# A change to a kernel

A Trainium2 kernel in raw Bass. Each change is traced through the code before it is run; then its result is given, and at the end why.

## The inputs

From the reference program:

~~~python
D_MODEL = 1024
BATCH = 1
SEQ = 256
DEPTH = 1
PLE_DIM = 256
MLA_HEADS = 8
QK_NOPE_DIM = 64
QK_ROPE_DIM = 32
V_HEAD_DIM = 64
Q_LORA_RANK = 384
KV_LORA_RANK = 256
ROPE_THETA = 10000.0
Q_BLOCK = 128
CONV_CHANNELS = 512
CONV_WIDTH = 31
MLA_WIDTH = MLA_HEADS * V_HEAD_DIM
D_MIX = MLA_WIDTH + CONV_CHANNELS
IN_PROJ_DIM = Q_LORA_RANK + KV_LORA_RANK + QK_ROPE_DIM + 2 * CONV_CHANNELS
D_FF = 2816
FFN_CONV_WIDTH = 3
NORM_EPS = 1e-6
DEPTH_2 = 2
CHUNK = 64
N_META = 16
DIFF_HEADS = 4
DIFF_HEAD_DIM = 64
DIFF_V_DIM = 2 * DIFF_HEAD_DIM
FOX_HEADS = 8
FOX_HEAD_DIM = 64
DIFF_QK_W = DIFF_HEADS * 2 * DIFF_HEAD_DIM
DIFF_V_W = DIFF_HEADS * DIFF_V_DIM
FOX_W = FOX_HEADS * FOX_HEAD_DIM
EVEN_IN_W = 2 * DIFF_QK_W + DIFF_V_W + 3 * FOX_W + FOX_HEADS
EVEN_MIX_W = DIFF_V_W + FOX_W
RET_HEADS = 4
RET_QK_DIM = D_MODEL // RET_HEADS
RET_V_DIM = 2 * RET_QK_DIM
RET_QK_W = RET_HEADS * RET_QK_DIM
RET_V_W = RET_HEADS * RET_V_DIM
RET_IN_W = 2 * RET_QK_W + 2 * RET_V_W
def setup_inputs(seed=0):
    out = dict(first_inputs(seed))
    for name, value in second_inputs(seed + 1).items():
        if name != "x":
            out[name + "_2"] = value
    return out
def setup_inputs(seed=0):
    import zlib
    import numpy as np
    out = dict(_drawn_inputs(seed))
    spreads = {}
    factors = {'g_q_a': 4.571,
     'g_kv_a': 3.035,
     'conv_b': 3.192,
     'conv_ln_b': 17.382,
     'ffn_dw_b': 8.0,
     'g_ple': 3.215,
     'diff_lambda_2': 5.55,
     'diff_subln_g_2': 35.53,
     'conv_ln_g': 2.726}
    for name, (base, spread) in spreads.items():
        noise = np.random.default_rng([zlib.crc32(name.encode()), seed]).standard_normal(out[name].shape)
        drawn = base * np.exp(spread * noise) if base else spread * noise
        out[name] = __import__('jax').numpy.asarray(drawn.astype(out[name].dtype))
    for name, factor in factors.items():
        out[name] = (out[name] * factor).astype(out[name].dtype)
    return out
~~~

## The kernel

This version passes the check below. Parts that the changes do not touch are left out, as marked.

~~~python
from contextlib import ExitStack
import numpy as np
import concourse.bass as bass
from concourse import mybir
F32 = mybir.dt.float32
F32R = mybir.dt.float32r
I32 = mybir.dt.int32
ALU = mybir.AluOpType
ACT = mybir.ActivationFunctionType
AX = mybir.AxisListType
P = 128
D = 1024
KD = D // P
N1 = 256
META = 16
N2 = N1 + META
HEADS, NOPE, ROPE, VDIM = 8, 64, 32, 64
# ... lines 18 to 24 left out
RH, RQK, RV = 4, 256, 512
CHUNK = 64
# ... lines 27 to 29 left out
SC1 = QHEAD ** -0.5
SC2 = 64 ** -0.5
NEG = -1.0e30
TOK = [(0, 80), (80, 128), (208, 64)]
# ... lines 34 to 40 stand in the diff
CHUNK_END = []
_p = _e = 0
for _name, _nc, _np in STAGES:
    C0[_name], P0[_name], E0[_name], PER[_name] = len(CHUNK_END), _p, _e, max(1, _nc // _np)
    _n = max(_nc, _np)
# ... lines 46 to 51 stand in the diff
def starts(rows):
    at, out = 0, {}
    for name, n in rows:
        out[name] = at
        at += n
    return out, at
R1AT, R1N = starts(ROWS1)
R2AT, R2N = starts(ROWS2)
UNITS = [(t, True, h, m) for t in (2, 1, 0) for h in range(4) for m in range(2)] + \
# ... lines 61 to 72 stand in the diff
    def up(self, by=1):
        self.n = self.n + by
        return self.n
def wait(eng, sem, value):
    if not isinstance(value, int) or value > 0:
        eng.wait_ge(sem, value)
def repeat(eng, turns, body):
    body(0)
    with eng.Fori(1, turns) as i:
        body(i)
def is_first(i):
    return isinstance(i, int) and i == 0
def at(i, n=1):
    return bass.ds(i, n)
def build(nc, a, out):
    with ExitStack() as ctx:
# ... lines 89 to 100 left out
        e_mem = sb("e_mem", [P, KD * N1])
        e = e_mem[:, :].rearrange("p (k n) -> p k n", k=KD)
        rw = e_mem[:, 0:4 * N2].rearrange("p (k n) -> p k n", k=4)
        sq = sb("sq", [P, 2, N2])
# ... lines 105 to 111 left out
        ta = sb("ta", [P, 2, N2])
        tb = sb("tb", [P, 2, N2])
        b_col = sb("b_col", [P, 4])
        ra = sb("ra", [P, 4, N2])
        fa = sb("fa", [P, 4, N2])
        ident = sb("ident", [P, P])
# ... lines 118 to 131 left out
        class Arena:
            def __init__(self):
                self.at = arena0
            def __call__(self, name, shape, dt=F32):
                size = 4 * int(np.prod(shape[1:]))
                t = nc.alloc_sbuf_tensor_at(name, shape, dt, offset=self.at)
                self.at += 32 * ((size + 31) // 32)
                return t
        m1 = Arena()
# ... lines 141 to 168 left out
        f1 = Arena()
        fh = f1("fh", [P, FT2, N2], F32R)
        fl = f1("fl", [P, FT2, N2], F32R)
        xr_at = f1.at
        xrh = f1("xrh", [P, KD, N2 + 2], F32R)
        xrl = f1("xrl", [P, KD, N2 + 2], F32R)
        gt = nc.alloc_sbuf_tensor_at("gt", [P, 2, 2 + N1], F32, offset=xr_at)
        e1 = Arena()
        qs = e1("qs", [P, 16, N2], F32R)
        ks = e1("ks", [P, 16, N2], F32R)
        ql = nc.alloc_sbuf_tensor_at("ql", [P, KD, N2], F32R, offset=y_at)
        ve = e1("ve", [P, 3, 1024])
        fg = e1("fg", [8, 4, N2])
        fgs = e1("fgs", [104, N2], F32R)
# ... lines 183 to 193 stand in the diff
        r2_at = r1.at
        rv = r1("rv", [P, 3, RH * RV])
        rs = r1("rs", [P, 2, 3, N2])
        rsq = r1("rsq", [P, 2, N2])
        r_rstd = r1("r_rstd", [P, N2])
        decay = r1("decay", [P, 4, 3, N2])
        r2 = Arena()
        r2.at = r2_at
# ... lines 202 to 208 stand in the diff
        ps = [ctx.enter_context(nc.psum_tensor(f"ps{b}", [P, 512], F32)) for b in range(8)]
        raw_landed = [sem("raw_landed0"), sem("raw_landed1")]
        w_hi_ready, w_lo_ready = sem("w_hi_ready"), sem("w_lo_ready")
        mm_done = sem("mm_done")
# ... lines 213 to 228 left out
        u_s_done, u_max, u_exp, u_alone, u_pn, u_t_done, u_pT, u_pv, u_ohi, u_o = (sem(n) for n in ("u_s_done", "u_max", "u_exp", "u_alone", "u_pn", "u_t_done", "u_pT", "u_pv", "u_ohi", "u_o"))
        gv_scaled, t0_ready, t1_ready, taps_ready, ge_ready, f_mul, f_hi, f_ready = (sem(n) for n in ("gv_scaled", "t0_ready", "t1_ready", "taps_ready", "ge_ready", "f_mul", "f_hi", "f_ready"))
        sig_ready = sem("sig_ready")
        qk_hi, q_twice, qk_ready, ve_ready, fb_done, fz_ready, fl_ready = (sem(n) for n in ("qk_hi", "q_twice", "qk_ready", "ve_ready", "fb_done", "fz_ready", "fl_ready"))
        sel_ready, cum_ready, cum_hi, cum_lo = (sem(n) for n in ("sel_ready", "cum_ready", "cum_hi", "cum_lo"))
        lam_sum, lam_exp, lam_one, lam_done, lam_ready = (sem(n) for n in ("lam_sum", "lam_exp", "lam_one", "lam_done", "lam_ready"))
        oasq_ready, oastat, oarstd, oan, oa_hi, oa_lo, gain_ready, u_inv = (sem(n) for n in ("oasq_ready", "oastat", "oarstd", "oan", "oa_hi", "oa_lo", "gain_ready", "u_inv"))
        relu_ready = sem("relu_ready")
        rqk_ready, rv_ready, rs_done, rs_ready, ro_done, ro_ready, rsq_ready, rstat, r_rstd_ready, ron_ready = (sem(n) for n in ("rqk_ready", "rv_ready", "rs_done", "rs_ready", "ro_done", "ro_ready", "rsq_ready", "rstat", "r_rstd_ready", "ron_ready"))
# ... lines 238 to 243 left out
        def f32(ap):
            return ap.bitcast(F32)
# ... lines 246 to 248 left out
        X_A, X_QKV, X_FFN, X_PLE, X_B, X_LN0, X_LN1, X_RET, X_LN2 = 0, 8, 13, 21, 29, 37, 45, 53, 61
        ALL, LAST = slice(0, N2), slice(META, N2)
# ... lines 251 to 255 left out
        def _(sp):
# ... lines 257 to 268 left out
            def columns(c, slot, w, kt, col, n=256):
                half = (kt + 1) // 2
                d, s = view(slot, kt, n), rows(w, kt)[:, :, at(col, n)]
                load(c, slot, (d[:, 0:half], s[:, 0:half]), (d[:, half:kt], s[:, half:kt]))
            def loop(name, count, w, kt):
                c = C0[name]
                def turn(i):
                    for u in range(2):
                        columns(c + 2 * i + u, (c + u) % 2, w, kt, 256 * (2 * i + u))
                repeat(sp, count // 2, turn)
            def deep(name, w, depth):
# ... lines 280 to 282 left out
                def turn(i):
                    for u in range(2):
                        for j, kt in enumerate(kts):
                            k = n * u + j
                            columns(c + 2 * n * i + k, (c + k) % 2, w[8 * j * P:(8 * j + kt) * P, :], kt, 256 * (2 * i + u))
# ... lines 288 to 315 left out
            columns(C0["ple"], C0["ple"] % 2, a["w_ple_proj"][0], 2, 0, D)
            def gate_up(i):
                for u in range(2):
                    c = C0["gate_up"] + u
                    d, col = view(c % 2, KD, 256), at(P * (2 * i + u), P)
                    load(c + 2 * i, c % 2, (d[:, :, 0:P], rows(a["w_ffn_gate"][0], KD)[:, :, col]),
                         (d[:, :, P:2 * P], rows(a["w_ffn_up"][0], KD)[:, :, col]))
            repeat(sp, FT // 2, gate_up)
# ... lines 324 to 334 stand in the diff
            deep("ffn_down0", a["ffn_w2_2"][0], FT2)
            rw = a["ret_w_in_2"][0]
            loop("ret_qk", 8, rw[:, 0:2048], KD)
            loop("ret_v", 8, rw[:, 2048:4096], KD)
            loop("ret_g", 8, rw[:, 4096:6144], KD)
# ... lines 340 to 342 left out
            for n in range(4):
                half, t = n // 2, n % 2
# ... lines 345 to 349 left out
        def _(pool):
# ... lines 351 to 360 left out
            def sums(n, values=None, cols=slice(0, N1)):
                for k in range(KD):
                    pool.wait_ge(sq_ready, KD * n + k + 1)
                    if k == 0:
                        wait(pool, stat_ready, n)
# ... lines 366 to 438 left out
                def turn(i):
                    for u in range(4):
                        m = 4 * i + u
                        pool.wait_ge(relu_ready, base - FT + m + 1)
                        pool.wait_ge(f_ready, base + m - 3)
                        nc.gpsimd.tensor_tensor(fa[:, u, cols], ra[:, u, cols], ra[:, u, cols], ALU.mult).then_inc(f_mul, 1)
                        if u % 2 == 1 and not (is_first(i) and u == 1):
                            for back in (3, 2):
                                low(m - back, (u - back) % 4)
# ... lines 448 to 465 left out
        def _(act):
# ... lines 467 to 476 left out
            def split_at(c):
                if c < CHUNKS:
                    split_hi(c % 2, c // 2, CHUNK_END[c - 2] if c >= 2 else 0)
            def split_in(name, i, per, k):
                c = C0[name] + 2 + k
                split_hi(c % 2, c // 2 + per // 2 * i, CHUNK_END[c - 2] + per * i)
# ... lines 483 to 658 left out
            for k in range(KD):
                act.wait_ge(h_ready, k + 1)
                A(xh[:, k, 0:N1], h[:, k, META:], ACT.Copy).then_inc(xh_ready, 1)
            nc.scalar.preload_act_table(ACT.Sigmoid)
            for j in range(4):
                p = P0["ple_gate"] + j
                act.wait_ge(mm_done, E0["ple_gate"] + j + 1)
                for m in range(2):
                    k = 2 * j + m
                    wait(act, h_ready, KD + k - 3 if k >= 4 else 0)
                    ins = A(ra[:, k % 4, 0:N1], ps[2 * (p % 2) + m][:, 0:N1], ACT.Sigmoid)
                    ins.then_inc(sig_ready, 1)
                split_at(C0["ple_gate"] + j + 2)
                for m in range(2):
# ... lines 673 to 690 stand in the diff
            link(A(fg[:, 2, :], fg[:, 1, :], ACT.Exp, scale=-1.0))
            A(fg[:, 3, :], fg[:, 2, :], ACT.Ln, bias=eps[0:8, 2:3]).then_inc(fl_ready, 1)
            act.wait_ge(cum_ready, 1)
            act.wait_ge(sel_ready, 3)
            for r0 in (0, 64):
# ... lines 696 to 703 stand in the diff
                    act.wait_ge(u_max, i + 1)
                    if i >= P2:
                        if i - P2 in ORDER:
                            act.wait_ge(u_t_done, ORDER[i - P2] + 1)
                        else:
                            act.wait_ge(u_pn, ORDER[i - P2 + 1] + 1)
                    A(p2[0:n, i % P2, 0:w], s2[0:n, i % 2, 0:w], ACT.Exp, bias=small[0:n, i, 1:2], scale=-1.0,
                      accum_out=small[0:n, i, 2:3]).then_inc(u_exp, 1)
                if i >= T_LAG and i - T_LAG in ORDER:
                    t, diff, hd, m = UNITS[i - T_LAG]
                    o = ORDER[i - T_LAG]
                    nq = TOK[t][1]
                    act.wait_ge(u_t_done, o + 1)
# ... lines 717 to 723 stand in the diff
                    o = ORDER[i - V_LAG]
# ... lines 725 to 731 stand in the diff
                        A(xh[:, 4 + hd // 2, q0:q0 + nq], ps[2 + g % 2][:, 0:nq], ACT.Copy).then_inc(u_ohi, 1)
            def diff_norm(n):
                if n in (0, 2, 4, 6):
                    hd = n // 2
                    act.wait_ge(u_ohi, 12)
                    A(oasq[:, hd, :], oa[:, hd, :], ACT.Square).then_inc(oasq_ready, 1)
                if n - 2 in (0, 2, 4, 6):
                    hd = (n - 2) // 2
                    act.wait_ge(oastat, hd + 1)
                    wait(act, oarstd, hd)
                    link(A(lnv[:, :], ps[1][:, 0:N2], ACT.Ln, bias=eps[:, 0:1], scale=1.0 / P))
                    A(oasq[:, hd, :], lnv[:, :], ACT.Exp, scale=-0.5).then_inc(oarstd, 1)
                if n - 5 in (0, 2, 4, 6):
# ... lines 745 to 766 stand in the diff
                            act.wait_ge(tile_ready, TILES[n] + k + 1)
                            A(xrh[:, k, cols], y[:, k, cols], ACT.Copy, scale=c1("ln_g_2", KD * j + k)).then_inc(xh_ready, 1)
                    for k in (2 * i, 2 * i + 1):
                        squares(n, k, y[:, k, cols], cols)
                    split_at(C0[name] + per * i + per - 1 + 2)
            def ffn_up(name, base, j, cols):
                def turn(i):
                    for u in range(2):
                        split_in(name, i, 2, u)
                        if u == 0 and is_first(i):
                            layer_stats(S_LN + j, j, cols)
                        for m in range(2):
                            t = 4 * i + 2 * u + m
                            act.wait_ge(raw_ready, base - FT + (16 if j else 0) + t + 1)
                            A(ra[:, 2 * u + m, cols], rw[:, 2 * u + m, cols], ACT.Relu, bias=b_col[:, 2 * u + m:2 * u + m + 1]).then_inc(relu_ready, 1)
                        if not (is_first(i) and u == 0):
                            for m in range(2):
                                high(4 * i + 2 * u + m - 2, 2 - 2 * u + m)
                    layer_apply(j, i, cols)
                def high(t, slot):
                    act.wait_ge(f_mul, base + t + 1)
                    A(fh[:, at(t), cols], fa[:, slot, cols], ACT.Copy).then_inc(f_hi, 1)
# ... lines 789 to 794 left out
            for c in range(8):
# ... lines 796 to 799 left out
                for m in range(2):
                    slot = 2 * (c % 2) + m
# ... lines 802 to 841 left out
        def _(dve):
# ... lines 843 to 852 left out
            def split_at(c):
                if c < CHUNKS:
                    split_lo(c, c % 2)
            def split_in(name, i, per, k):
                c = C0[name] + 2 + k
                split_lo(c + per * i, c % 2)
# ... lines 859 to 1048 left out
            def gate_up(i):
# ... lines 1050 to 1084 left out
            def residual(n, name, per, j, x0, cols):
                def columns(i):
                    if i > 0:
                        return
                    if j < 3:
                        dve.wait_ge(gb_hi, j + 1)
                        for c, gain in enumerate(("ln_g_2", "ln_b_2")):
                            r0 = R1AT[gain] + KD * j
                            V.tensor_tensor(xrl[:, :, N2 + c], col1[:, r0:r0 + KD], f32(xrh[:, :, N2 + c]), ALU.subtract)
                    if j > 0:
                        dve.wait_ge(hn_ready, KD * j)
                def put(k, bank):
                    V.scalar_tensor_tensor(y[:, k, cols], h[:, k, cols], ALPHA, bank[:, 0:size(cols)], ALU.mult, ALU.add).then_inc(tile_ready, 1)
# ... lines 1098 to 1103 left out
            for j in range(4):
                for k in (2 * j, 2 * j + 1):
                    dve.wait_ge(sig_ready, k + 1)
                    V.tensor_tensor(ta[:, k % 2, 0:N1], ra[:, k % 4, 0:N1], e[:, k, :], ALU.mult).then_inc(post_ready, 1)
                    dve.wait_ge(post_ready, 2 * KD + k + 1)
                    V.tensor_tensor(h[:, k, META:], h[:, k, META:], ta[:, k % 2, 0:N1], ALU.add).then_inc(h_ready, 1)
# ... lines 1110 to 1142 stand in the diff
            link(V.scalar_tensor_tensor(fg[:, 1, :], fg[:, 0, :], 0.0, fg[:, 3, :], ALU.min, ALU.subtract))
            link(V.tensor_tensor_scan(fg[:, 2, :], ones_row[:, :], fg[:, 1, :], 0.0, ALU.mult, ALU.add))
            V.tensor_scalar(fg[:, 0, :], fg[:, 2, :], -1.0 / SC2, None, ALU.mult).then_inc(cum_ready, 1)
            dve.wait_ge(cum_hi, 2)
            for r0 in (0, 64):
                V.tensor_tensor(fgs[r0 + 32:r0 + 40, :], fg[:, 0, :], f32(fgs[0:8, :]), ALU.subtract).then_inc(cum_lo, 1)
# ... lines 1149 to 1163 stand in the diff
                    t, diff, hd, m = UNITS[u]
                    n, w = TOK[t][1], SEEN[t]
                    pu, inv = p2[0:n, u % P2, 0:w], small[0:n, u, 3:4]
                    dve.wait_ge(u_exp, u + 1)
                    link(V.reciprocal(inv, small[0:n, u, 2:3]))
                    if diff and m == 1:
                        link(V.tensor_tensor(inv, inv, neg_lam[0:n, :], ALU.mult))
                        dve.wait_ge(u_alone, ORDER[u] + 1)
                        V.scalar_tensor_tensor(pu, pu, inv, p2[0:n, (u - 1) % P2, 0:w], ALU.mult, ALU.add).then_inc(u_pn, 1)
                    else:
                        V.tensor_scalar(pu, pu, inv, None, ALU.mult).then_inc(u_alone if diff else u_pn, 1)
                if i >= V_LAG + LOW_LAG:
                    t, diff, hd, m = UNITS[i - V_LAG - LOW_LAG]
                    if not diff and hd % 2 == 1:
                        g = 12 + (ORDER[i - V_LAG - LOW_LAG] - 12) // 2
                        q0, nq = TOK[t]
                        dve.wait_ge(u_ohi, g + 1)
                        V.tensor_tensor(xl[:, 4 + hd // 2, q0:q0 + nq], ps[2 + g % 2][:, 0:nq], f32(xh[:, 4 + hd // 2, q0:q0 + nq]),
                                        ALU.subtract).then_inc(u_o, 1)
            sub_gain = small[:, 63, 0:1]
            V.tensor_scalar(sub_gain, c2("diff_subln_g_2", 0), 1.0 - LAM_INIT, None, ALU.mult).then_inc(gain_ready, 1)
            def diff_norm(n):
                if n - 3 in (0, 2, 4, 6):
                    hd = (n - 3) // 2
                    dve.wait_ge(gain_ready, 1)
                    dve.wait_ge(oarstd, hd + 1)
                    V.scalar_tensor_tensor(oa[:, hd, :], oa[:, hd, :], sub_gain, oasq[:, hd, :], ALU.mult, ALU.mult).then_inc(oan, 1)
                if n - 6 in (0, 2, 4, 6):
# ... lines 1192 to 1201 stand in the diff
                V.scalar_tensor_tensor(var[:, cols], ps[4][:, 0:size(cols)], 1.0 / D, musq[:, cols], ALU.mult, ALU.subtract).then_inc(var_ready, 1)
                dve.wait_ge(rstd_ready, n + 1)
            def layer_apply(n, j, k, cols):
                V.tensor_tensor(y[:, at(k), cols], y[:, at(k), cols], mu[:, cols], ALU.add).then_inc(sub_ready, 1)
                dve.wait_ge(sub_ready, KD * j + k + 1)
                V.tensor_tensor(y[:, at(k), cols], y[:, at(k), cols], rstd[:, n % 3, cols], ALU.mult).then_inc(norm_ready, 1)
            def raw_tiles(event, bank, slot, n, done, used, cols):
                w = size(cols)
                dve.wait_ge(mm_done, event)
                wait(dve, raw_ready, done)
                for m in range(2):
                    V.scalar_tensor_tensor(ta[:, m, cols], mu[:, cols], ps[bank + m][:, w:w + 1], ps[bank + m][:, 0:w], ALU.mult, ALU.add).then_inc(raw_sub, 1)
                wait(dve, *used)
# ... lines 1215 to 1217 left out
                for m in range(2):
                    dve.wait_ge(raw_sub, done + m + 1)
                    V.tensor_tensor(rw[:, slot + m, cols], ta[:, m, cols], rstd[:, n % 3, cols], ALU.mult).then_inc(raw_ready, 1)
            def ffn_up(name, base, j, cols):
                raw0 = base + (16 if j else 0)
                def turn(i):
                    for u in range(2):
                        if u == 0 and is_first(i):
                            layer_var(S_LN + j, j, cols)
                        t = 4 * i + 2 * u
                        raw_tiles(E0[name] + 2 * i + u + 1, 2 * ((P0[name] + u) % 2), 2 * u, S_LN + j, raw0 + t, (relu_ready, base + t - 2), cols)
                        split_in(name, i, 2, u)
                    layer_apply(S_LN + j, j, i, cols)
# ... lines 1231 to 1235 left out
            for c in range(8):
                if c == 0:
                    layer_var(S_LN + 1, 1, ALL)
                raw_tiles(E0["ret_qk"] + c + 1, 2 * ((P0["ret_qk"] + c) % 2), 2 * (c % 2), S_LN + 1, FT2 + 2 * c, (rqk_ready, 2 * c - 2),
                          LAST if c < 4 else ALL)
                split_at(C0["ret_qk"] + c + 2)
                for k in RET_TILES[c]:
# ... lines 1243 to 1249 stand in the diff
                    hd, st = u // 3, u % 3
                    t0, sn = TOK[st]
                    dve.wait_ge(rs_done, u + 1)
# ... lines 1253 to 1264 left out
            def ret_gate(i):
                for u in range(2):
                    for m in range(2):
# ... lines 1268 to 1271 left out
                        V.tensor_tensor(fa[:, 2 * u + m, LAST], ra[:, 2 * u + m, LAST], o_tiles[:, at(t), LAST], ALU.mult).then_inc(y_mul, 1)
# ... lines 1273 to 1280 left out
            for n in range(4):
                half, t = n // 2, n % 2
# ... lines 1283 to 1285 left out
        def _(pe):
            T = nc.tensor
            rows_x, rows_q, rows_r, rows_f, rows_g = (xh, xl), (qxh, qxl), (xrh, xrl), (fh, fl), (gh, gl)
            def three(dst, w, x, first, last):
                T.matmul(dst, w[0], x[0], start=first, stop=False)
                T.matmul(dst, w[0], x[1], start=False, stop=False)
                return T.matmul(dst, w[1], x[0], start=False, stop=last)
            def tile(slot, at0, n):
                return whi[:, slot, at0:at0 + n], wlo[:, slot, at0:at0 + n]
            def product(c, slot, outs, x, at_x, cols, kt=KD, k0=0, first=True, last=True, ready=None, order=None):
                order = order or range(kt)
                halves = 0
                for n, k in enumerate(order):
                    half = 1 if (k + 1) * cols <= CH // 2 else 2
# ... lines 1300 to 1311 left out
            def x_from(base):
                return lambda k: pe.wait_ge(x_ready, base + k + 1)
            def f_from(base):
                return lambda k: pe.wait_ge(f_ready, base + k + 1)
            def outputs(name, turns, at_x, x, ready, free, per_pair, behind=None, first=0):
                def turn(i):
                    for u in range(2):
                        j = first + 2 * i + u
                        wait(pe, free, per_pair(j - 2))
                        start = u == 0 and is_first(i)
                        product(C0[name] + j, (C0[name] + u) % 2, pair(name, u, size(at_x)), x, at_x, 256,
                                ready=ready if start else None).then_inc(mm_done, 1)
                        if start and behind is not None:
                            behind()
                repeat(pe, turns, turn)
# ... lines 1327 to 1456 left out
            T.matmul(ps[6][:, 0:1], ones[0:1, :], lam_s[:, 4:5], start=True, stop=True).then_inc(lam_done, 1)
            outputs("mix_out", 2, TOK1, rows_x, mixed, tile_ready, lambda j: TILES[S_MIX] + 2 * j + 2 if not isinstance(j, int) or j >= 0 else 0)
            pe.wait_ge(p_ready, 1)
            pe.wait_ge(w_lo_ready, 2 * (C0["ple"] + 1))
            for j in range(4):
# ... lines 1462 to 1466 left out
                ins.then_inc(mm_done, 1)
# ... lines 1468 to 1473 left out
            for j in range(4):
                pe.wait_ge(tile_ready, TILES[S_FFN] + 2 * j - 2)
                for q, kt in enumerate(kts):
                    c = C0["down"] + 3 * j + q
                    product(c, c % 2, pair("down", j, N1), rows_f, TOK1, 256, kt=kt, k0=8 * q, first=q == 0, last=q == 2,
                            ready=f_from(0) if j == 0 else None).then_inc(mm_done, 1)
                if j == 1:
# ... lines 1481 to 1511 stand in the diff
                    ins = T.matmul(s, ql[r, unit // 2, q0:q0 + n], ks[r, unit, 0:w], start=False, stop=diff)
                    if not diff:
                        pe.wait_ge(cum_lo, 2)
# ... lines 1515 to 1556 stand in the diff
            def even_mix(k):
                pe.wait_ge(oa_lo, k + 1) if k < 4 else pe.wait_ge(u_o, 12)
            for j in range(4):
                wait(pe, tile_ready, TILES[S_LN] + 2 * (j - 1) if j >= 2 else 0)
                product(C0["even_out"] + j, (C0["even_out"] + j) % 2, pair("even_out", j, N2), rows_x, ALL, 256,
                        ready=even_mix if j == 0 else None).then_inc(mm_done, 1)
            def raw(cols):
                return slice(cols.start, N2 + 2)
            def mlp(j, layer, x0, raw0, hidden0, cols):
                outputs(f"ffn_up{layer}", FT2 // 4, raw(cols), rows_r, x_from(x0), raw_out,
                        lambda t: raw0 + t + 1 if not isinstance(t, int) or t >= 0 else 0, behind=lambda: stat(S_LN + j, cols))
                pe.wait_ge(raw_out, raw0 + FT2 // 2)
                outputs_deep(f"ffn_down{layer}", S_LN + j + 1, cols, rows_f, FT2, f_from(hidden0))
            mlp(0, 0, X_LN0, 0, FT, ALL)
            raw_from = lambda j: FT2 // 2 + j + 1
            outputs("ret_qk", 2, raw(LAST), rows_r, x_from(X_LN1), raw_out, raw_from, behind=lambda: stat(S_LN + 1, ALL))
# ... lines 1573 to 1579 stand in the diff
                for st in range(3):
                    u = 3 * hd + st
                    t0, sn = TOK[st]
                    wait(pe, rs_ready, u - 1)
                    tq = max(t0, META)
                    for kt in range(2):
                        ins = T.matmul(ps[4 + u % 2][0:sn, tq:N2], rqk[:, hd, 2 + kt, t0:t0 + sn], rqk[:, hd, kt, tq:N2], start=kt == 0, stop=kt == 1)
                    ins.then_inc(rs_done, 1)
            def ret_stat(n):
                hd = n // 4
                pe.wait_ge(rsq_ready, n + 1)
                wait(pe, r_rstd_ready, hd - 1)
                T.matmul(ps[hd % 2][:, 0:N1], ones[:, :], rsq[:, n % 2, LAST], start=n % 4 == 0, stop=n % 4 == 3).then_inc(rstat, 1)
            ret_scores(0)
            for hd in range(RH):
# ... lines 1595 to 1597 left out
                for q in range(4):
                    n = 4 * hd + q
                    wait(pe, ro_ready, n - 1)
# ... lines 1601 to 1624 left out
def constants():
    c = {"c_ident": np.eye(P)}
    rot = np.zeros((QHEAD, QHEAD))
    half = ROPE // 2
# ... lines 1629 to 1632 left out
    row, col = np.arange(P)[:, None], np.arange(P)[None, :]
    c["c_mask1"] = np.concatenate([np.zeros((P, P)), np.where(col <= row, 0.0, NEG)], axis=1)
    pos = np.arange(N2)
    chunk = (pos + CHUNK - META) // CHUNK
    mask2, alibi, decay = np.zeros((P, 3, N2)), np.zeros((P, 4, 3, N2)), np.zeros((P, 4, 3, N2))
    for t, (q0, n) in enumerate(TOK):
# ... lines 1639 to 1641 left out
        for hd in range(4):
# ... lines 1643 to 1660 left out
~~~

## The check

Each version is built for the chip and then run in the instruction-level simulator with its race detector on. The run must end, and the outputs must be finite and agree with the reference within bounds. A version can fail by a data race, a semaphore race, a deadlock, NaN or inf, wrong values, a read of memory that it has not written, or a refusal by the build. The simulator fills memory that was never written with NaN and refuses most reads of bytes that still belong to an earlier tile.

## Change 1, to the kernel above

~~~diff
--- before.py
+++ after.py
@@ -34,7 +34,8 @@
 SEEN = [80, 208, 272]
 CH = 2048
 STAGES = [("qkv_in", 3, 3), ("conv_in", 4, 4), ("q", 2, 4), ("kv", 1, 5), ("mix_out", 4, 4), ("ple", 1, 4),
-          ("gate_up", 22, 22), ("down", 12, 4), ("ple_gate", 4, 4), ("even_qk", 8, 8), ("even_v", 4, 4),
+          ("gate_up", 22, 22), ("down", 12, 4), ("ple_gate", 4, 4), ("even_dqk", 4, 4), ("even_v0", 2, 2),
+          ("even_fqk", 4, 4), ("even_v1", 2, 2),
           ("even_out", 4, 4), ("ffn_up0", 16, 16), ("ffn_down0", 16, 4), ("ret_qk", 8, 8), ("ret_v", 8, 8),
           ("ret_g", 8, 8), ("ret_out", 8, 4), ("ffn_up1", 16, 16), ("ffn_down1", 16, 4)]
 C0, P0, E0, PER = {}, {}, {}, {}
@@ -46,6 +47,7 @@
     CHUNK_END += [_e + (_n * (j + 1)) // _nc if _name != "kv" else _e + _n for j in range(_nc)]
     _p, _e = _p + _np, _e + _n
 CHUNKS = len(CHUNK_END)
+assert P0["even_dqk"] % 2 == P0["even_v0"] % 2 == P0["even_fqk"] % 2 == 0
 ROWS1 = [("g_mix_post", 8), ("g_ffn_pre", 8), ("g_ffn_post", 8), ("g_ple", 8), ("ln_g_2", 32), ("ln_b_2", 32)]
 ROWS2 = [("ffn_dw_w", 66), ("ffn_dw_b", 22), ("conv_b", 4), ("conv_ln_g", 4), ("conv_ln_b", 4), ("g_q_a", 3), ("g_kv_a", 2),
          ("diff_subln_g_2", 1)]
@@ -61,12 +63,13 @@
         [(t, False, h, 0) for t in (2, 1, 0) for h in range(8)]
 OUTS = [i for i, (t, d, h, m) in enumerate(UNITS) if not d or m == 1]
 ORDER = {i: n for n, i in enumerate(OUTS)}
-SBANK = (4, 5, 0)
-T_LAG, V_LAG = 3, 5
-LOW_LAG, AHEAD = 1, 1
-EARLY = 2
-NORM = 24 + V_LAG
+T_LAG, V_LAG = 4, 5
+LOW_LAG = 1
+DIFF = 24
+NORM = DIFF + V_LAG
 P2, PT2 = 4, 3
+def score_bank(i):
+    return 4 + i % 2 if i < DIFF else (4, 5, 0)[i % 3]
 class Count:
     def __init__(self, n=0):
         self.n = n
@@ -183,11 +186,9 @@
         sel = e1("sel", [104, 8], F32R)
         alibi = e1("alibi", [P, 4, 3, N2])
         mask2 = e1("mask2", [P, 3, N2])
-        e2 = Arena()
-        e2.at = xr_at
-        s2, p2 = ta, ra
-        oa = e2("oa", [P, 4, N2])
-        pt2 = e2("pt2", [P, PT2, 3, P])
+        s2, p2, oa = ta, ra, rw
+        pt2 = [mem.rearrange("p (k n) -> p k n", k=3) for mem in
+               (e_mem[:, 4 * N2:4 * N2 + 3 * P], e_mem[:, 4 * N2 + 3 * P:4 * N2 + 6 * P], sq[:, :, :].rearrange("p k n -> p (k n)")[:, 0:3 * P])]
         oasq = fa
         r1 = Arena()
         rqk = r1("rqk", [P, RH, 4, N2])
@@ -202,7 +203,7 @@
         gh = r2("gh", [P, 16, N2], F32R)
         gl = r2("gl", [P, 16, N2], F32R)
         otok = nc.alloc_sbuf_tensor_at("otok", [P, 2, D], F32, offset=arena0)
-        for area in (m1, f1, e2):
+        for area in (m1, f1):
             assert area.at <= nc.sbuf_usable_end, (area.at, nc.sbuf_usable_end)
         for area in (e1, r1, r2):
             assert area.at <= xr_at, (area.at, xr_at)
@@ -324,11 +325,8 @@
             deep("down", a["w_ffn_down"][0], FT)
             loop("ple_gate", 4, a["w_ple_gate"][0], KD)
             ew = a["even_w_in_2"][0]
-            for j, col in enumerate([0, 256, 512, 768, 1536, 1792, 2048, 2304]):
-                c = C0["even_qk"] + j
-                columns(c, c % 2, ew, KD, col)
-            for j, col in enumerate([1024, 1280, 2560, 2816]):
-                c = C0["even_v"] + j
+            for j, col in enumerate([0, 256, 512, 768, 1024, 1280, 1536, 1792, 2048, 2304, 2560, 2816]):
+                c = C0["even_dqk"] + j
                 columns(c, c % 2, ew, KD, col)
             loop("even_out", 4, a["even_w_out_2"][0], KD)
             loop("ffn_up0", 16, a["ffn_w1_2"][0], KD)
@@ -673,18 +671,17 @@
                     k = 2 * j + m
                     act.wait_ge(h_ready, KD + k + 1)
                     A(xrh[:, k, 0:N2], h[:, k, :], ACT.Copy).then_inc(xh_ready, 1)
-            def even_qk(i):
-                for c in range(4):
-                    act.wait_ge(mm_done, E0["even_qk"] + 4 * i + c + 1)
-                    for m in range(2):
-                        s0 = 8 * i + 2 * (2 * (c % 2) + m)
-                        bank = ps[2 * ((P0["even_qk"] + c) % 2) + m]
-                        for half in range(2):
-                            r = slice(64 * half, 64 * half + 64)
-                            ins = A((qs if c < 2 else ks)[r, at(s0 + half), :], bank[r, 0:N2], ACT.Copy)
-                        ins.then_inc(qk_hi, 1)
-                    split_in("even_qk", i, 4, c)
-            repeat(act, 2, even_qk)
+            def qk_high(c, turn, chunk):
+                act.wait_ge(mm_done, CHUNK_END[chunk])
+                for m in range(2):
+                    s0 = 8 * turn + 2 * (2 * (c % 2) + m)
+                    for half in range(2):
+                        r = slice(64 * half, 64 * half + 64)
+                        ins = A((qs if c % 4 < 2 else ks)[r, s0 + half, :], ps[2 * (c % 2) + m][r, 0:N2], ACT.Copy)
+                    ins.then_inc(qk_hi, 1)
+            for c in range(4):
+                qk_high(c, 0, C0["even_dqk"] + c)
+                split_at(C0["even_dqk"] + c + 2)
             nc.scalar.preload_act_table_set("natural_log_exp_and_others")
             act.wait_ge(fz_ready, 1)
             link(A(fg[:, 1, :], fg[:, 0, :], ACT.Abs))
@@ -696,8 +693,8 @@
                 A(fgs[r0:r0 + 8, :], fg[:, 0, :], ACT.Copy).then_inc(cum_hi, 1)
             def even_unit(i):
                 diff_norm(i - NORM)
-                if i == EARLY + 6:
-                    split_at(C0["even_v"] + 5)
+                if i == DIFF + 4:
+                    split_at(C0["even_out"] + 1)
                 if i < len(UNITS):
                     t, diff, hd, m = UNITS[i]
                     n, w = TOK[t][1], SEEN[t]
@@ -717,7 +714,7 @@
                     wait(act, u_pv, o + 1 - PT2)
                     for b in range(t + 1):
                         kn = TOK[b][1]
-                        ins = A(pt2[0:kn, o % PT2, b, 0:nq], ps[6 + o % 2][0:kn, P * b:P * b + nq], ACT.Copy)
+                        ins = A(pt2[o % PT2][0:kn, b, 0:nq], ps[6 + o % 2][0:kn, P * b:P * b + nq], ACT.Copy)
                     ins.then_inc(u_pT, 1)
                 if i >= V_LAG and i - V_LAG in ORDER:
                     t, diff, hd, m = UNITS[i - V_LAG]
@@ -725,7 +722,7 @@
                     q0, nq = TOK[t]
                     if diff:
                         act.wait_ge(u_pv, o + 1)
-                        A(oa[:, hd, q0:q0 + nq], ps[2 + o % 2][:, 0:nq], ACT.Copy).then_inc(u_ohi, 1)
+                        A(oa[:, hd, q0:q0 + nq], ps[6 + o % 2][:, 3 * P:3 * P + nq], ACT.Copy).then_inc(u_ohi, 1)
                     elif hd % 2 == 1:
                         g = 12 + (o - 12) // 2
                         act.wait_ge(u_pv, o + 1)
@@ -745,22 +742,20 @@
                     hd = (n - 5) // 2
                     act.wait_ge(oan, hd + 1)
                     A(xh[:, hd, :], oa[:, hd, :], ACT.Copy).then_inc(oa_hi, 1)
-            for i in range(EARLY):
-                even_unit(i)
-            def even_v(i):
-                for u in range(2):
-                    if u == 0 or is_first(i):
-                        split_in("even_v", i, 2, u)
-            repeat(act, 2, even_v)
-            for i in range(EARLY, len(UNITS) + V_LAG):
+            for c in range(8):
+                for i in range(3 * c, 3 * c + 3):
+                    even_unit(i)
+                if 2 <= c < 6:
+                    qk_high(c + 2, 1, C0["even_v0"] + c)
+                if c < 7:
+                    split_at(C0["even_v0"] + c + 2)
+            for i in range(DIFF, len(UNITS) + V_LAG):
                 even_unit(i)
             def residual(n, name, per, j, cols):
                 for i in range(4):
                     for q in range(per - 1):
                         split_at(C0[name] + per * i + q + 2)
                     if i == 0 and j < 3:
-                        if j == 0:
-                            act.wait_ge(oa_lo, 4)
                         raw_columns(j)
                     if j < 3:
                         for k in (2 * i, 2 * i + 1):
@@ -1110,33 +1105,26 @@
                 split_at(C0["ple_gate"] + j + 2)
                 for k in (2 * j, 2 * j + 1):
                     x_low(X_B, k, h[:, k, :], dst=(xrh, xrl))
-            def even_qk(i):
-                for c in range(4):
-                    for m in range(2):
-                        n = 2 * (c % 2) + m
-                        s0 = 8 * i + 2 * n
-                        bank = ps[2 * ((P0["even_qk"] + c) % 2) + m]
-                        dve.wait_ge(qk_hi, 8 * i + 2 * c + m + 1)
-                        for half in range(2):
-                            r, other = (slice(64 * k, 64 * k + 64) for k in (half, 1 - half))
-                            if c < 2:
-                                ins = V.tensor_tensor(ql[r, at(4 * i + n), :], bank[r, 0:N2], f32(qs[r, at(s0 + half), :]), ALU.subtract)
-                            else:
-                                ins = V.tensor_tensor(ks[other, at(s0 + half), :], bank[r, 0:N2], f32(ks[r, at(s0 + half), :]), ALU.subtract)
-                        ins.then_inc(qk_ready, 1)
-                    split_in("even_qk", i, 4, c)
-            def values(name, dst, ready):
-                def turn(i):
-                    for u in range(2):
-                        b = 2 * ((P0[name] + u) % 2)
-                        dve.wait_ge(mm_done, E0[name] + 2 * i + u + 1)
-                        for t, (r0, bank, c) in enumerate([(0, b, 0), (0, b, 256), (64, b + 1, 0)]):
-                            n = TOK[t][1]
-                            V.tensor_copy(dst[0:n, t, at(256 * (2 * i + u), 256)], ps[bank][r0:r0 + n, c:c + 256]).then_inc(ready, 1)
-                        if name != "even_v" or u == 0 or is_first(i):
-                            split_in(name, i, 2, u)
-                return turn
-            repeat(dve, 2, even_qk)
+            def qk_low(c, turn):
+                for m in range(2):
+                    n = 2 * (c % 2) + m
+                    s0 = 8 * turn + 2 * n
+                    bank = ps[2 * (c % 2) + m]
+                    dve.wait_ge(qk_hi, 8 * turn + 2 * (c % 4) + m + 1)
+                    for half in range(2):
+                        r, other = (slice(64 * k, 64 * k + 64) for k in (half, 1 - half))
+                        if c % 4 < 2:
+                            ins = V.tensor_tensor(ql[r, 4 * turn + n, :], bank[r, 0:N2], f32(qs[r, s0 + half, :]), ALU.subtract)
+                        else:
+                            ins = V.tensor_tensor(ks[other, s0 + half, :], bank[r, 0:N2], f32(ks[r, s0 + half, :]), ALU.subtract)
+                    ins.then_inc(qk_ready, 1)
+            def value_tiles(dst, b, j, ready):
+                for t, (r0, bank, c) in enumerate([(0, b, 0), (0, b, 256), (64, b + 1, 0)]):
+                    n = TOK[t][1]
+                    V.tensor_copy(dst[0:n, t, at(256 * j, 256)], ps[bank][r0:r0 + n, c:c + 256]).then_inc(ready, 1)
+            for c in range(4):
+                qk_low(c, 0)
+                split_at(C0["even_dqk"] + c + 2)
             dve.wait_ge(fb_done, 1)
             V.tensor_scalar(fg[:, 0, :], ps[7][0:8, 0:N2], f_bias[:, 0:1], None, ALU.add).then_inc(fz_ready, 1)
             dve.wait_ge(fl_ready, 1)
@@ -1149,15 +1137,15 @@
             dve.wait_ge(table_in, 32)
             def even_unit(i):
                 diff_norm(i - NORM)
-                if i == EARLY + 6:
-                    split_at(C0["even_v"] + 5)
+                if i == DIFF + 4:
+                    split_at(C0["even_out"] + 1)
                 if i < len(UNITS):
                     t, diff, hd, m = UNITS[i]
                     n, w = TOK[t][1], SEEN[t]
                     dve.wait_ge(u_s_done, i + 1)
                     wait(dve, u_exp, i - 1)
                     mask = alibi[0:n, hd, t, 0:w] if diff else mask2[0:n, t, 0:w]
-                    V.tensor_tensor_reduce(s2[0:n, i % 2, 0:w], ps[SBANK[i % 3]][0:n, 0:w], mask, -SC2, 3.0e38,
+                    V.tensor_tensor_reduce(s2[0:n, i % 2, 0:w], ps[score_bank(i)][0:n, 0:w], mask, -SC2, 3.0e38,
                                            ALU.add, ALU.min, small[0:n, i, 1:2]).then_inc(u_max, 1)
                 if 1 <= i <= len(UNITS):
                     u = i - 1
@@ -1192,10 +1180,17 @@
                     hd = (n - 6) // 2
                     dve.wait_ge(oa_hi, hd + 1)
                     V.tensor_tensor(xl[:, hd, :], oa[:, hd, :], f32(xh[:, hd, :]), ALU.subtract).then_inc(oa_lo, 1)
-            for i in range(EARLY):
-                even_unit(i)
-            repeat(dve, 2, values("even_v", ve, ve_ready))
-            for i in range(EARLY, len(UNITS) + V_LAG + LOW_LAG):
+            for c in range(8):
+                for i in range(3 * c, 3 * c + 3):
+                    even_unit(i)
+                if 2 <= c < 6:
+                    qk_low(c + 2, 1)
+                else:
+                    dve.wait_ge(mm_done, CHUNK_END[C0["even_v0"] + c])
+                    value_tiles(ve, 2 * (c % 2), c if c < 2 else c - 4, ve_ready)
+                if c < 7:
+                    split_at(C0["even_v0"] + c + 2)
+            for i in range(DIFF, len(UNITS) + V_LAG + LOW_LAG):
                 even_unit(i)
             def layer_var(n, j, cols):
                 dve.wait_ge(mu_ready, j + 1)
@@ -1243,7 +1238,12 @@
                     layer_apply(S_LN + 1, 1, k, ALL)
                 for k in RET_TILES[c - 1] if c else ():
                     x_low(X_RET, k, h[:, k, :], cols=ALL)
-            repeat(dve, 4, values("ret_v", rv, rv_ready))
+            def ret_values(i):
+                for u in range(2):
+                    dve.wait_ge(mm_done, E0["ret_v"] + 2 * i + u + 1)
+                    value_tiles(rv, 2 * ((P0["ret_v"] + u) % 2), 2 * i + u, rv_ready)
+                    split_in("ret_v", i, 2, u)
+            repeat(dve, 4, ret_values)
             dve.wait_ge(decay_in, 16)
             for u in range(3 * RH + 6):
                 if u < 3 * RH:
@@ -1481,31 +1481,27 @@
                     stat(S_E)
             stat(S_FFN)
             outputs("ple_gate", 2, TOK1, rows_x, x_from(X_PLE), sig_ready, lambda j: 2 * j + 2)
-            outputs("even_qk", 4, ALL, rows_r, x_from(X_B), qk_ready, lambda j: 2 * j + 2)
-            def values(name, turns, x, free):
-                def turn(i):
-                    for u in range(2):
-                        j = 2 * i + u
-                        slot, b = (C0[name] + u) % 2, 2 * ((P0[name] + u) % 2)
-                        wait(pe, free, 3 * (j - 1))
-                        pe.wait_ge(w_lo_ready, 2 * (C0[name] + j + 1))
-                        for q0, bank, c in ((0, b, 0), (TOK[1][0], b, 256), (N2 - P, b + 1, 0)):
-                            for k in range(KD):
-                                ins = three(ps[bank][:, c:c + 256], [v[:, k, q0:q0 + P] for v in x], tile(slot, 256 * k, 256), k == 0, k == KD - 1)
-                        ins.then_inc(mm_done, 1)
-                repeat(pe, turns, turn)
+            outputs("even_dqk", 2, ALL, rows_r, x_from(X_B), qk_ready, lambda j: 2 * j + 2)
+            def value_products(slot, b, x):
+                for q0, bank, c in ((0, b, 0), (TOK[1][0], b, 256), (N2 - P, b + 1, 0)):
+                    for k in range(KD):
+                        ins = three(ps[bank][:, c:c + 256], [v[:, k, q0:q0 + P] for v in x], tile(slot, 256 * k, 256), k == 0, k == KD - 1)
+                    yield ins
             pe.wait_ge(gates_in, 32)
             for k in range(KD):
                 ins = T.matmul(ps[7][0:8, 0:N2], wf[:, k, :], h[:, k, :], start=k == 0, stop=k == KD - 1)
             ins.then_inc(fb_done, 1)
             def even_unit(i):
-                if i == EARLY + 1:
+                if i == DIFF:
+                    pe.wait_ge(qk_ready, 16)
+                    pe.wait_ge(q_twice, 16)
+                if i == DIFF + 2:
                     pe.wait_ge(ve_ready, 12)
                 if i < len(UNITS):
                     t, diff, hd, m = UNITS[i]
                     (q0, n), w = TOK[t], SEEN[t]
-                    wait(pe, u_max, i - 2)
-                    s = ps[SBANK[i % 3]][0:n, 0:w]
+                    wait(pe, u_max, i - 1 if i < DIFF + 2 else i - 2)
+                    s = ps[score_bank(i)][0:n, 0:w]
                     unit = 2 * hd + m if diff else 8 + hd
                     r = slice(64 * (unit % 2), 64 * (unit % 2) + 64)
                     T.matmul(s, qs[:, unit, q0:q0 + n], ks[:, unit, 0:w], start=True, stop=False)
@@ -1515,42 +1511,59 @@
                         rows = slice(r.start, r.start + 40)
                         ins = T.matmul(s, sel[rows, hd:hd + 1].broadcast_to([40, n]), fgs[rows, 0:w], start=False, stop=True)
                     ins.then_inc(u_s_done, 1)
-                if i >= T_LAG + AHEAD and i - T_LAG - AHEAD in ORDER:
-                    t, o = UNITS[i - T_LAG - AHEAD][0], ORDER[i - T_LAG - AHEAD]
+                if i >= T_LAG and i - T_LAG in ORDER:
+                    t, o = UNITS[i - T_LAG][0], ORDER[i - T_LAG]
                     nq = TOK[t][1]
                     pe.wait_ge(u_pn, o + 1)
-                    wait(pe, u_pT, o - 1)
+                    wait(pe, u_ohi if o < 14 else u_pT, o - 1)
                     for b in range(t + 1):
                         k0, kn = TOK[b]
-                        ins = T.transpose(ps[6 + o % 2][0:kn, P * b:P * b + nq], p2[0:nq, (i - T_LAG - AHEAD) % P2, k0:k0 + kn], ident[0:nq, 0:nq])
+                        ins = T.transpose(ps[6 + o % 2][0:kn, P * b:P * b + nq], p2[0:nq, (i - T_LAG) % P2, k0:k0 + kn], ident[0:nq, 0:nq])
                     ins.then_inc(u_t_done, 1)
-                if i >= V_LAG + AHEAD and i - V_LAG - AHEAD in ORDER:
-                    t, diff, hd, m = UNITS[i - V_LAG - AHEAD]
-                    o, nq = ORDER[i - V_LAG - AHEAD], TOK[UNITS[i - V_LAG - AHEAD][0]][1]
+                if i >= V_LAG and i - V_LAG in ORDER:
+                    t, diff, hd, m = UNITS[i - V_LAG]
+                    o, nq = ORDER[i - V_LAG], TOK[UNITS[i - V_LAG][0]][1]
                     pe.wait_ge(u_pT, o + 1)
                     if diff:
-                        g, r, v0, vn = o, slice(0, P), P * hd, P
-                        wait(pe, u_ohi, g - 1)
+                        dst, v0, vn = ps[6 + o % 2][:, 3 * P:3 * P + nq], P * hd, P
+                        if o == 0:
+                            pe.wait_ge(ve_ready, 6)
                     else:
-                        g, r, v0, vn = 12 + (o - 12) // 2, slice(64 * (hd % 2), 64 * (hd % 2) + 64), 512 + 64 * hd, 64
-                        pe.wait_ge(u_ohi, g - 1) if g < 14 else pe.wait_ge(u_o, g - 13)
+                        g, v0, vn = 12 + (o - 12) // 2, 512 + 64 * hd, 64
+                        dst = ps[2 + g % 2][64 * (hd % 2):64 * (hd % 2) + 64, 0:nq]
+                        wait(pe, u_o, g - 13)
                     for b in range(t + 1):
                         kn = TOK[b][1]
-                        ins = T.matmul(ps[2 + g % 2][r, 0:nq], ve[0:kn, b, v0:v0 + vn], pt2[0:kn, o % PT2, b, 0:nq], start=b == 0, stop=b == t)
+                        ins = T.matmul(dst, ve[0:kn, b, v0:v0 + vn], pt2[o % PT2][0:kn, b, 0:nq], start=b == 0, stop=b == t)
                     ins.then_inc(u_pv, 1)
-                n = i - NORM - AHEAD - 1
+                n = i - NORM - 1
                 if n in (0, 2, 4, 6):
                     pe.wait_ge(oasq_ready, n // 2 + 1)
                     wait(pe, oarstd, n // 2)
                     T.matmul(ps[1][:, 0:N2], ones[:, :], oasq[:, n // 2, :], start=True, stop=True).then_inc(oastat, 1)
-            pe.wait_ge(qk_ready, 16)
-            pe.wait_ge(q_twice, 16)
-            for i in range(EARLY):
-                even_unit(i)
-            values("even_v", 2, rows_r, ve_ready)
-            pe.wait_ge(ve_ready, 9)
+            freed = [(qk_ready, 6), (qk_ready, 8), (ve_ready, 3), (ve_ready, 6), (qk_ready, 10), (qk_ready, 12), (qk_ready, 14), (qk_ready, 16)]
             pe.wait_ge(fz_ready, 1)
-            for i in range(EARLY, len(UNITS) + V_LAG + AHEAD):
+            pe.wait_ge(q_twice, 8)
+            pe.wait_ge(qk_ready, 8)
+            for c in range(8):
+                chunk = C0["even_v0"] + c
+                pe.wait_ge(*freed[c])
+                if 2 <= c < 6:
+                    for k in range(KD):
+                        pe.wait_ge(w_lo_ready, 2 * chunk + 1 + k // 4)
+                        for m in range(2):
+                            ins = three(ps[2 * (c % 2) + m][:, 0:N2], tile(chunk % 2, 256 * k + P * m, P), [v[:, k, ALL] for v in rows_r], k == 0, k == KD - 1)
+                        if k == KD - 1:
+                            ins.then_inc(mm_done, 1)
+                        if k in (2, 5, 7):
+                            even_unit(3 * c + (2, 5, 7).index(k))
+                else:
+                    pe.wait_ge(w_lo_ready, 2 * (chunk + 1))
+                    for t, ins in enumerate(value_products(chunk % 2, 2 * (c % 2), rows_r)):
+                        if t == 2:
+                            ins.then_inc(mm_done, 1)
+                        even_unit(3 * c + t)
+            for i in range(DIFF, len(UNITS) + V_LAG):
                 even_unit(i)
             pe.wait_ge(u_max, len(UNITS))
             pe.wait_ge(oarstd, 4)
@@ -1573,7 +1586,14 @@
             outputs("ret_qk", 2, raw(ALL), rows_r, None, raw_out, raw_from, first=4)
             pe.wait_ge(raw_out, FT2 // 2 + 8)
             pe.wait_ge(x_ready, X_RET + KD)
-            values("ret_v", 4, rows_x, rv_ready)
+            def ret_values(i):
+                for u in range(2):
+                    wait(pe, rv_ready, 3 * (2 * i + u - 1))
+                    pe.wait_ge(w_lo_ready, 2 * (C0["ret_v"] + 2 * i + u + 1))
+                    for ins in value_products((C0["ret_v"] + u) % 2, 2 * ((P0["ret_v"] + u) % 2), rows_x):
+                        pass
+                    ins.then_inc(mm_done, 1)
+            repeat(pe, 4, ret_values)
             pe.wait_ge(rv_ready, 24)
             pe.wait_ge(rqk_ready, 16)
             def ret_scores(hd):
~~~

### Trace

1. Hunks in order.
 - STAGES: `even_qk`/`even_v` become `even_dqk` 4, `even_v0` 2, `even_fqk` 4, `even_v1` 2, with a parity assert.
 - Lags: `T_LAG` 4, `V_LAG` 5, `DIFF` 24; `score_bank` replaces `SBANK`.
 - Buffers: `e2` goes; `oa` is `rw` (in `e_mem`), `pt2` is two pieces of `e_mem` and one of `sq`.
 - SP: one list of 12 column offsets.
 - ACT: `qk_high`, then eight chunks with three units each; the `oa_lo` wait before `raw_columns(0)` goes.
 - DVE: `qk_low`, `value_tiles`, the same eight chunks; `ret_values`.
 - PE: a `freed` table, units inside the chunks, diff PV output in columns 384 to 511 of banks 6 and 7; `ret_values`.

2. Stages and columns. Both totals stay 12 chunks and 12 products, so later `C0`, `P0`, `E0` are unchanged. Offsets 0..768 serve dqk, 1024 and 1280 v0, 1536..2304 fqk, 2560 and 2816 v1. `value_tiles(ve, 2 * (c % 2), c if c < 2 else c - 4, ve_ready)` maps c=0,1,6,7 to column groups 0,1,2,3. Diff reads `v0 = P * hd` below 512, which v0 fills; fox reads from 512, which v1 fills.

3. New views. `e_mem` has 2048 columns; `oa` takes 0 to 1087, `pt2` 1088 to 1855. `sq` has 544 columns and 384 are used. All are F32 access patterns, the `pt2` pieces with splits of 3 by 128. SBUF use does not grow.

4. Is `e` or `sq` still live at the first write? The first `pt2` copy on ACT is at i=5. ACT has earlier waited `h_ready, KD + k + 1` for every k, and DVE's add into `h` comes behind `post_ready`, whose producer read `e[:, k, :]`; `e` is therefore spent. `sq` is first written for o=2 at i=9. The Pool sums feed statistics that the finished `h` depends on; the full chain is in left-out lines. On the far side, the last PV is o=35, slot 2, the `sq` piece; ACT waits `u_pv, o + 1` = 36 for it before reaching `squares`. `rw` is next written by `raw_tiles` after `ffn_up0`, which follows the even_out product and its `oa_lo` wait. This closes.

5. Does the removed `act.wait_ge(oa_lo, 4)` leave `xrh` unprotected? It guarded `oa` when that lay over `xrh`; it no longer does. DVE's matching lines touch columns `N2 + c`, while PE chunks read `v[:, k, ALL]`, columns 0 to 271. The body of `raw_columns` is left out. The wide write of `xrh[:, k, cols]` waits `tile_ready`, behind even_out products that PE runs after every chunk.

6. Chunk banks 0 to 3. Chunk c uses 2*(c%2) and the next one.
 - c=0 waits `(qk_ready, 6)`: dqk chunks 0 and 2 used banks 0 and 1, and chunk 2 ends at count 6. c=1 waits 8.
 - c=2,3 wait `ve_ready` 3 and 6.
 - c=4,5 wait `qk_ready` 10 and 12, filled by c=2,3; c=6,7 wait 14 and 16.
 - `qk_low` waits `qk_hi` before reading, so ACT's read of that bank is also finished.
 For c=4 `qk_high(6, 1, ...)` gives `6 % 4 = 2`, hence `ks`, s0 = 8, matching chunk column 2048. The columns of `ql` are 4 to 7.

7. Score banks. Units below 24 alternate 4 and 5. `wait(pe, u_max, i - 1 if i < DIFF + 2 else i - 2)`: unit 2 waits 1, so unit 0 has been read. Unit 24 (bank 4) waits 23, so unit 22 is read; unit 25 (bank 5) waits 24. Unit 26 takes bank 0 behind `ve_ready, 12`. Unit 27 (bank 4) waits 25, so unit 24 is read. Unit 29 (bank 0) waits 27, so unit 26 is read.

8. Banks 6 and 7 now hold transposes in columns 0 to 383 and PV in 384 to 511. Can PE write a bank that ACT reads? T(o=0) runs at i=5; PV(0) at i=6 waits `u_pT, 1`, so ACT's copy has ended. PV's `start` clears the bank's bits, not its data, as the Trainium skill's PSUM page says, and the transposes need no further accumulation. T(o=2) reuses bank 6 behind `u_ohi` 1, so PV(0) has been read.
 At the border: T(12) waits 11, which covers o=10; T(13) waits 12, which covers o=11 in bank 7. T(14) waits `u_pT` 13, which covers T(12); fox PV has left these banks. Closed.

9. Fox PV banks 2 and 3. First PV is unit 24 at i=29, after `ve_ready, 12` at i=26. g=12 and 13 need no more; g=14 waits `u_o` 1, the DVE read of g=12 at i=31, while PE reaches g=14 at i=33. The pair of heads takes separate 64-partition halves, and ACT reads only after the odd head's PV.

10. Slots of `p2` and `pt2`. ACT at i=5 waits `u_t_done` 1 for slot 1; PE issues T(1) in its own unit 5, after score 5. At i=4 slot 0 waits `u_pn` 1, from DVE unit 2. `pt2` slot o%3 waits `u_pv` o-2, so PV(o-3) is complete.

11. Deadlock, first trips. PE c=0 needs v0's `w_lo`, split after dqk c=2. Unit 2 needs `u_max` 1. DVE finishes units 0 to 2, then copies chunk 0 (`mm_done` comes at t=2 before PE's unit 2), then splits v0+2. PE c=1 needs v0+1, already split. Unit 5's T(1) needs `u_pn` 1 from DVE i=2.
 PE c=2 needs `ve_ready` 3 and v0+2. Unit 6's PV waits `u_pT` 1 (ACT i=5) and `ve_ready` 6 (DVE after unit 5, chunk 1 done). Nothing there needs PE unit 6.

12. Middle and last trips. In c=2, `mm_done` is incremented at k=7 before unit 8; ACT serves unit 8 and then `qk_high(4)`. Unit 8's PV(1) needs `u_pT` 2 from ACT i=7. PE c=4 needs v0+4, split after c=2's `qk_low`, and unit 12 is not needed for that.
 At i=24 PE waits `qk_ready` 16, met by DVE's c=5. At i=26 `ve_ready` 12 needs DVE unit 23 and chunk 7, both past. `split_at(C0["even_out"] + 1)` at 28 waits the end of chunk 7; the residual continues from even_out+2, so every chunk is split once.

13. Norm tail. ACT i=29 waits `u_ohi` 12, reached by itself at i=28 (unit 23). PE at i=30 waits `oasq_ready` 1; ACT at i=31 waits `oastat` 1; DVE at i=32 `oarstd`; ACT 34 `oan`; DVE 35 `oa_hi`. No cycle. Bank 1 was last read at chunk 6.

14. First half of the scores: PE waits `qk_ready, 8` and `q_twice, 8`. The writer of `q_twice` is left out. The old total of 16 for 16 `qs` units fits one count per unit, and `qk_hi` still counts 8 per turn; no printed line contradicts it. Turn 1 writes `qs` 8 to 15, which diff units do not read. `fgs` and `sel` are used only by fox behind `cum_lo`.

15. `ret_values` keeps the old waits: `rv_ready` 3*(j-1), `w_lo_ready` for j, and one `mm_done` on the last matmul. In the last product j=7 PE waits 18, which frees the pair used by j=5.

16. Weighing. No fault was found. The riskiest new access is PV written into a bank shared with transposes; `pe.wait_ge(u_pT, o + 1)` before it and `u_ohi` o-1 before the next transpose close it. The remaining doubt is the unseen granularity of `q_twice` and the earlier readers of `sq`. The forecast is a pass.

Verdict before the run: it passes the check (chance of passing: 82 in 100).

### Result

The version passed the check.

## Why change 1 passed

A near version deadlocked:

~~~text
DeadlockException: Deadlock detected!
simulate(): machine quiescent with 23 timeline(s) still parked — deadlock:
  Core 0: PE waits for ACT, ACT waits for PE.
  The program has branches, so an instruction said to be still to come may never run.
  Core 0: PE is stuck at I-9273 (Matmult, kernel.py:1521): u_ohi (Sem194) is 11 and must be >= 12. ACT I-2634 (Activation, kernel.py:725) would add 1, but comes 5 instructio
~~~

From that version to this one:

~~~diff
--- before.py
+++ after.py
@@ -64,5 +64,5 @@
 OUTS = [i for i, (t, d, h, m) in enumerate(UNITS) if not d or m == 1]
 ORDER = {i: n for n, i in enumerate(OUTS)}
-T_LAG, V_LAG = 4, 6
+T_LAG, V_LAG = 4, 5
 LOW_LAG = 1
 DIFF = 24
~~~

The tightest place is where ACT's `p2` slot reuse meets the bank sharing. The change puts diff PV output in columns 384 to 511 of banks 6 and 7, so a transpose now waits `wait(pe, u_ohi if o < 14 else u_pT, o - 1)`. Before an exp, ACT waits `act.wait_ge(u_t_done, ORDER[i - P2] + 1)` on PE's transposes, and it makes the `u_ohi` increments later in the same unit.

At i=29 the transpose of o=13 (unit 25, lag 4) needs `u_ohi` 12. ACT's exp of unit 29 needs `u_t_done` 14, which that same transpose gives. The twelfth `u_ohi` comes from o=11, unit 23, at ACT unit 23 + `V_LAG`. With `V_LAG` 5 that is i=28, where ACT needs only `u_t_done` 13, and the transpose of o=12 needs only `u_ohi` 11, made at i=26.

With 6 it is i=29, behind the exp: PE waits for ACT and ACT for PE. PE's own order closes a second cycle there: the `oa` copy also waits `u_pv` 12, and the PV of o=11 then falls in PE's unit 29, after the transpose of o=13. The message fits: `u_ohi` is 11 and must be 12, and ACT still has its exp and three `pt2` copies before the `oa` copy as fifth. Its printed text does not show ACT's own wait, so `u_t_done` 14 is read from the code. The rule is in the code: an increment must not stand behind a wait on the instruction it releases.

On a chip. No chip run of this version is shown, and a pass in the simulator leaves that open.

The trace in hindsight. The forecast was right. Step 8 noted that T(13) waits `u_ohi` 12, and step 13 that ACT reaches 12 at i=28; together these make the pass, but no step set ACT's `u_t_done` 14 wait at i=29, or PE's PV of o=11 at i=28, beside them, so the margin of one unit went unseen.
Step 10 is false in "PE issues T(1) in its own unit 5", and step 11 in "Unit 5's T(1)": unit 5 issues o=0 (unit 1); o=1 is unit 3, issued at i=7.
Steps 4, 5 and 14 rested partly on left-out lines: earlier `sq` users, `raw_columns`, and the writer of `q_twice`. The pass settles these for the simulator only.

To carry over. When a change makes a transpose wait for the evacuation of an output sharing its bank, find the loop unit in which the evacuating engine makes that increment, and check that neither it nor the output it evacuates stands behind that same transpose, through the engine's own wait or through PE's order, especially where units pass from one out of two to every unit.
